# A change to a kernel

A Trainium2 kernel in Tile for eight cores. Each change is traced through the code before it is run; then its result is given, and at the end why.

## The inputs

From the reference program:

~~~python
D_MODEL = 1024
BATCH = 1
SEQ = 512
DEPTH = 2
N_EVEN = (DEPTH + 1) // 2
N_ODD = DEPTH // 2
D_FF = 2816
GRID_W = 64
Q_BLOCK = 128
ROPE_THETA = 10000.0
EPS = 1e-6
MLA_HEADS = 8
MLA_Q_RANK = 256
MLA_KV_RANK = 128
MLA_NOPE = 64
MLA_ROPE = 32
MLA_V = 64
DIFF_HEADS = 8
DIFF_HEAD = 32
AB_SIZES = (MLA_Q_RANK, MLA_KV_RANK, MLA_ROPE,
            DIFF_HEADS * 2 * DIFF_HEAD, DIFF_HEADS * 2 * DIFF_HEAD, DIFF_HEADS * 2 * DIFF_HEAD)
AB_SPLITS = [int(v) for v in np.cumsum(AB_SIZES)[:-1]]
AB_IN = int(sum(AB_SIZES))
AB_CAT = MLA_HEADS * MLA_V + DIFF_HEADS * 2 * DIFF_HEAD
C_HEADS = 16
C_KV_HEADS = 4
C_GROUPS = C_HEADS // C_KV_HEADS
C_HEAD = 64
C_SIZES = (C_HEADS * C_HEAD, C_KV_HEADS * C_HEAD, C_KV_HEADS * C_HEAD)
C_SPLITS = [int(v) for v in np.cumsum(C_SIZES)[:-1]]
C_IN = int(sum(C_SIZES))
kernel_name = "hybrid_mla_diff_axialgqa_macaron"
~~~

The reference program's inputs, by name, type and shape, before any split over the cores:

~~~text
x: bfloat16 [1, 512, 1024]
ffn1_norm: bfloat16 [2, 1024]
ffn1_w_gate: bfloat16 [2, 1024, 2816]
ffn1_w_up: bfloat16 [2, 1024, 2816]
ffn1_w_down: bfloat16 [2, 2816, 1024]
mix_norm: bfloat16 [2, 1024]
ffn2_norm: bfloat16 [2, 1024]
ffn2_w_gate: bfloat16 [2, 1024, 2816]
ffn2_w_up: bfloat16 [2, 1024, 2816]
ffn2_w_down: bfloat16 [2, 2816, 1024]
ab_w_in: bfloat16 [1, 1024, 1952]
mla_q_lora_norm: bfloat16 [1, 256]
mla_w_uq: bfloat16 [1, 256, 768]
mla_kv_lora_norm: bfloat16 [1, 128]
mla_w_ukv: bfloat16 [1, 128, 1024]
mla_q_norm: bfloat16 [1, 96]
mla_k_norm: bfloat16 [1, 96]
diff_q_norm: bfloat16 [1, 32]
diff_k_norm: bfloat16 [1, 32]
diff_lambda_q1: bfloat16 [1, 32]
diff_lambda_k1: bfloat16 [1, 32]
diff_lambda_q2: bfloat16 [1, 32]
diff_lambda_k2: bfloat16 [1, 32]
diff_subln: bfloat16 [1, 64]
ab_w_out: bfloat16 [1, 1024, 1024]
c_w_in: bfloat16 [1, 1024, 1536]
c_q_norm: bfloat16 [1, 64]
c_k_norm: bfloat16 [1, 64]
c_w_out: bfloat16 [1, 1024, 1024]
~~~

## The kernel

This version passes the check below. Parts that the changes do not touch are left out, as marked.

~~~python
import math
import numpy as np
import ml_dtypes
from concourse import mybir, bass
from concourse.kernels.custom_comms.mesh import tile_mesh_einops_device as mesh
BF = mybir.dt.bfloat16
HF = mybir.dt.float16
F32 = mybir.dt.float32
I32 = mybir.dt.int32
ACT = mybir.ActivationFunctionType
ALU = mybir.AluOpType
AX = mybir.AxisListType
GROUPS = [list(range(8))]
EPS = 1e-6
D, FF = 1024, 2816
FS = FF // 8
FCH = [(0, 128), (128, 128), (256, 96)]
NB, TB, TO = 2, 256, 32
MAGIC = 1597463007.0
def input_shard_spec():
    c8 = ("core_a", "core_b", "hbm")
    return {
# ... lines 23 to 50 left out
class Tl:
    def __init__(self, slots, make, name=''):
        self.name = name
        self.slots, self.make, self.t, self.users = slots, make, None, []
    def alloc(self):
        if self.t is None:
            self.t = self.make()
    def __getitem__(self, k):
        self.alloc()
        return self.t[k]
class Slots:
    def __init__(self, n):
        self.n, self.order = n, []
class Op:
    __slots__ = ("eng", "dur", "fn", "preds", "succs", "prio", "end", "left", "tiles", "idx", "lat", "rank")
class Program:
    def __init__(self):
        self.ops, self.last_w, self.readers = [], {}, {}
    def rec(self, eng, dur, fn, r=(), w=(), lat=0.16, rank=None, hold=()):
        op = Op()
        op.eng, op.dur, op.fn, op.lat, op.rank = eng, dur, fn, lat, rank
        op.preds, op.succs, op.idx = set(), [], len(self.ops)
        op.tiles = []
        def norm(k):
            return k if isinstance(k, tuple) else (k, None)
        for k in r:
            k = norm(k)
            self._touch(op, k[0])
            for kk, o in self.last_w.get(k[0], {}).items():
                if kk is None or k[1] is None or kk == k[1]:
                    op.preds.update(o)
            self.readers.setdefault(k[0], {}).setdefault(k[1], []).append(op)
        for k in w:
            k = norm(k)
            self._touch(op, k[0])
            lw = self.last_w.setdefault(k[0], {})
            for kk, o in lw.items():
                if kk is None or k[1] is None or kk == k[1]:
                    op.preds.update(o)
            rd = self.readers.setdefault(k[0], {})
            for kk, o in rd.items():
                if kk is None or k[1] is None or kk == k[1]:
                    op.preds.update(p for p in o if p is not op)
                    rd[kk] = []
            if k[1] is None:
                self.last_w[k[0]] = {None: [op]}
            else:
                lw[k[1]] = [op]
        op.preds.discard(op)
        for k in hold:
            self._touch(op, k)
        self.ops.append(op)
        return op
# ... lines 104 to 109 left out
    def schedule(self):
        ops = self.ops
# ... lines 112 to 118 left out
        free, avail, order = {}, {}, []
# ... lines 120 to 136 left out
        while n < len(ops):
            best = None
            for e, l in avail.items():
                c = [(x, o) for o in l for x in (est(o),) if x is not None]
                if not c:
                    continue
                t0 = min(x for x, _ in c)
                if best is None or t0 < best[0]:
                    best = (t0, c)
            if best is None:
                print([(e, [(o.idx, [k for k, t in NAMES.items() if t in o.tiles and t not in t.slots.order] if False else [(x.name, [u.idx for u in x.slots.order[len(x.slots.order) - x.slots.n].users if u.end is None]) for x in o.tiles if x not in x.slots.order and len(x.slots.order) >= x.slots.n]) for o in l]) for e, l in avail.items()])
            assert best is not None, "schedule stuck"
            t0, c = best
            x, o = min(((x, o) for x, o in c if x <= t0 + 0.03),
                       key=lambda q: (q[1].rank if q[1].rank is not None else 0, -q[1].prio, q[1].idx))
            o.end = x + o.dur
            free[o.eng] = o.end
            avail[o.eng].remove(o)
            for tl in o.tiles:
                if tl not in tl.slots.order:
                    tl.slots.order.append(tl)
            for q in o.succs:
                q.left -= 1
# ... lines 160 to 165 left out
def kernel(tc, ins, outs):
    nc = tc.nc
    out = outs[0]
    P = Program()
    rec = P.rec
# ... lines 171 to 174 left out
    ):
        pid = nc.sync.partition_id()
        slot_tab = {}
        def T(pool, shape, dt, name, bufs=None, tag=None):
            tag = tag or name
            if bufs is None:
                return Tl(None, lambda: pool.tile(shape, dt, name=name))
            if tag not in slot_tab:
                slot_tab[tag] = Slots(bufs)
            assert slot_tab[tag].n == bufs
            return Tl(slot_tab[tag], lambda: pool.tile(shape, dt, name=name, tag=tag, bufs=bufs), name)
        def const(shape, dt, name):
            return T(wp, shape, dt, name)
        def bank(shape, dt, name):
            return T(pp, shape, dt, name, 5, "bank")
        chain, nload = [], [0]
        def load(tl, sub, dst, src, us, paced=True):
            def fn():
                ld = nc.sync.dma_start(out=dst(), in_=src())
                if paced:
                    if len(chain) >= 2:
                        tc.add_manual_dep(
                            ld.ins, chain[-2],
                            mybir.DependencyInfo(mybir.DependencyClass.Sync, mybir.DependencyReason.SCHED_ONLY),
                            reason="pace")
                    chain.append(ld.ins.name)
            nload[0] += 1
            rec("SP", us, fn, w=[(tl, sub)], lat=2.0 if paced else 1.6, rank=nload[0])
        xtok = const([64, D], BF, "xtok")
        load(xtok, None, lambda: xtok[:], lambda: ins["x"][0], 0.6, False)
        ident_d = nc.inline_tensor(np.eye(128, dtype=np.float32).astype(ml_dtypes.bfloat16), name="ident_c")
        idh_d = nc.inline_tensor(np.eye(128, dtype=np.float16), name="identh_c")
        tab_d = nc.inline_tensor(_tables(), name="rope_c")
        ident = const([128, 128], BF, "ident")
        load(ident, None, lambda: ident[:], lambda: ident_d[:, :], 0.4, False)
        grow = const([51, 128], BF, "grow")
        for i, nm in enumerate(("ffn1_norm", "mix_norm", "ffn2_norm")):
            load(grow, i, lambda i=i: grow[16 * i:16 * i + 16, :],
                 lambda nm=nm: ins[nm].rearrange("l (c p) -> (l c) p", p=128), 0.4, False)
        load(grow, 3, lambda: grow[48:50, :], lambda: ins["mla_q_lora_norm"][0].rearrange("(c p) -> c p", p=128), 0.4, False)
        load(grow, 4, lambda: grow[50:51, :], lambda: ins["mla_kv_lora_norm"][:, :], 0.4, False)
        W = {}
        def load_ffn(nm, l, paced=True):
            g = const([128, 8, FS], BF, f"wg_{nm}_{l}")
            u = const([128, 8, FS], BF, f"wu_{nm}_{l}")
            d = const([128, 3, D], BF, f"wd_{nm}_{l}")
            gs = ins[f"{nm}_w_gate"][l].rearrange("(c p) f -> p c f", p=128)
            us = ins[f"{nm}_w_up"][l].rearrange("(c p) f -> p c f", p=128)
            for h in range(2):
                load(g, h, lambda h=h: g[:, 4 * h:4 * h + 4], lambda h=h: gs[:, 4 * h:4 * h + 4], 1.1, paced)
                load(u, h, lambda h=h: u[:, 4 * h:4 * h + 4], lambda h=h: us[:, 4 * h:4 * h + 4], 1.1, paced)
            ds = ins[f"{nm}_w_down"][l]
            load(d, 0, lambda: d[:, 0:2], lambda: ds[0:256].rearrange("(k p) n -> p k n", p=128), 1.5, paced)
            load(d, 1, lambda: d[0:96, 2], lambda: ds[256:352], 0.6, paced)
            W[nm, l] = (g, u, d)
        load_ffn("ffn1", 0, False)
        idh = const([128, 128], HF, "idh")
        load(idh, None, lambda: idh[:], lambda: idh_d[:, :], 0.4, False)
        tab = const([128, 6, 4, 32], F32, "tab")
        load(tab, None, lambda: tab[:], lambda: tab_d[:, :, :, :], 1.2)
        gb = const([128, 320], BF, "gb")
        for i, (nm, lo, hi, o) in enumerate((
            ("diff_q_norm", 0, 32, 0), ("diff_q_norm", 0, 32, 32), ("diff_k_norm", 0, 32, 64), ("diff_k_norm", 0, 32, 96),
            ("mla_k_norm", 64, 96, 128), ("mla_k_norm", 0, 64, 160), ("mla_q_norm", 64, 96, 224), ("mla_q_norm", 0, 64, 256),
        )):
            load(gb, i, lambda o=o, n=hi - lo: gb[:, o:o + n],
                 lambda nm=nm, lo=lo, hi=hi: ins[nm][0, lo:hi].partition_broadcast(128), 0.4, False)
        subl = const([128, 64], BF, "subl")
        load(subl, None, lambda: subl[:], lambda: ins["diff_subln"][0].partition_broadcast(128), 0.4, False)
        lamv = const([128, 4, 32], BF, "lamv")
        for i, nm in enumerate(("diff_lambda_q1", "diff_lambda_k1", "diff_lambda_q2", "diff_lambda_k2")):
            load(lamv, i, lambda i=i: lamv[:, i], lambda nm=nm: ins[nm][0].partition_broadcast(128), 0.4, False)
        wab = const([128, 8, 224], BF, "wab")
        wlat = const([128, 8, 384], BF, "wlat")
        ab = ins["ab_w_in"][0].rearrange("(c p) n -> p c n", p=128)
        load(wlat, None, lambda: wlat[:], lambda: ab[:, :, 0:384], 2.4)
        load(wab, 0, lambda: wab[:, :, 0:64], lambda: ab[:, :, bass.ds(1440 + pid * 64, 64)], 0.8)
        load(wab, 1, lambda: wab[:, :, 64:128], lambda: ab[:, :, bass.ds(416 + pid * 64, 64)], 0.8)
        load(wab, 2, lambda: wab[:, :, 128:192], lambda: ab[:, :, bass.ds(928 + pid * 64, 64)], 0.8)
        load(wab, 3, lambda: wab[:, :, 192:224], lambda: ab[:, :, 384:416], 0.7)
        wuq = const([128, 2, 96], BF, "wuq")
        uq = ins["mla_w_uq"][0].rearrange("(c p) n -> p c n", p=128)
        load(wuq, 0, lambda: wuq[:, :, 0:32], lambda: uq[:, :, 64:96], 0.4)
        load(wuq, 1, lambda: wuq[:, :, 32:96], lambda: uq[:, :, 0:64], 0.4)
        wukv = const([128, 128], BF, "wukv")
        load(wukv, None, lambda: wukv[:], lambda: ins["mla_w_ukv"][0], 0.4)
        wabo = const([128, D], BF, "wabo")
        load(wabo, 0, lambda: wabo[0:64], lambda: ins["ab_w_out"][0, bass.ds(pid * 64, 64), :], 0.5)
        load(wabo, 1, lambda: wabo[64:128], lambda: ins["ab_w_out"][0, bass.ds(512 + pid * 64, 64), :], 0.5)
        load_ffn("ffn2", 0)
        load_ffn("ffn1", 1)
        gc = const([128, 192], BF, "gc")
        for i, (o, nm) in enumerate(((0, "c_q_norm"), (64, "c_q_norm"), (128, "c_k_norm"))):
            load(gc, i, lambda o=o: gc[:, o:o + 64], lambda nm=nm: ins[nm][0].partition_broadcast(128), 0.4)
        wc = const([128, 8, 256], BF, "wc")
        cw = ins["c_w_in"][0].rearrange("(c p) n -> p c n", p=128)
        load(wc, 0, lambda: wc[:, :, 0:64], lambda: cw[:, :, bass.ds(1280 + (pid // 2) * 64, 64)], 0.8)
        load(wc, 1, lambda: wc[:, :, 64:192], lambda: cw[:, :, bass.ds(pid * 128, 128)], 0.8)
        load(wc, 2, lambda: wc[:, :, 192:256], lambda: cw[:, :, bass.ds(1024 + (pid // 2) * 64, 64)], 0.8)
        wco = const([128, D], BF, "wco")
        load(wco, None, lambda: wco[:], lambda: ins["c_w_out"][0], 0.8)
        load_ffn("ffn2", 1)
        def pe(cols, fn, r, w, hold=()):
            rec("PE", cols / 1950.0, fn, r, w, lat=0.2, hold=hold)
        def act(n, fn, r, w, ps=True):
            rec("ACT", (0.055 if ps else 0.1) + n / 1200.0, fn, r, w, lat=0.16)
        def dve(n, fn, r, w, ps=True):
            rec("DVE", (0.07 if ps else 0.065) + n / 960.0, fn, r, w, lat=0.16)
        V = nc.vector
        warm = const([128, 1], F32, "warm")
# ... lines 285 to 288 left out
        def st_tile(shape, dt, name):
            return T(pp, shape, dt, name, 1, "st")
# ... lines 291 to 293 left out
        dve(51, lambda: V.tensor_copy(gall[:], gps[:]), [gps], [gall])
        def gain(nm, l):
            i = ("ffn1_norm", "mix_norm", "ffn2_norm").index(nm)
            return lambda: gall[:, 16 * i + 8 * l:16 * i + 8 * l + 8]
# ... lines 298 to 307 left out
        X = [const([128, 8, TO], F32, f"X{b}") for b in range(NB)]
# ... lines 309 to 314 left out
        act(256, lambda: nc.scalar.copy(X[1][:], xps[:, :, TO:2 * TO]), [xps], [X[1]])
        def norm_own(b, g):
            x = X[b]
            sq = T(ap, [128, 8, TO], HF, "sq", 2)
            act(256, lambda: nc.scalar.activation(sq[:], x[:], ACT.Square, scale=1.0 / 32), [x], [sq], False)
            st = st_tile([128, TO], F32, "stn")
            def stat():
                for c in range(8):
                    nc.tensor.matmul(st[:], ones[:], sq[:, c, :], start=c == 0, stop=c == 7)
            pe(400, stat, [ones, sq], [st])
            xg = T(ap, [128, 8, TO], F32, "xg", 2)
            dve(256, lambda: V.tensor_tensor(xg[:], x[:], g().unsqueeze(2).to_broadcast([128, 8, TO]), op=ALU.mult), [x, gall], [xg], False)
            ms = T(ap, [128, TO], F32, "ms", 2)
            dve(TO, lambda: V.tensor_scalar(ms[:], st[:], EPS, None, op0=ALU.add), [st], [ms])
            y = rsqrt(ms, [128, TO], "n")
            xn = T(ap, [128, 8, TO], HF, "xn", 3)
            dve(256, lambda: V.tensor_tensor(xn[:], xg[:], y[:].unsqueeze(1).to_broadcast([128, 8, TO]), op=ALU.mult), [xg, y], [xn], False)
            return xn
        def gather(xn, name="ev", nch=8, bufs=3):
            ev = T(ap, [128, nch, 8, TO], HF, name, bufs)
            rec("Pool", 0.9 + 1.46 * nch / 8,
                lambda: mesh(tc, ev[:], xn[:], repeat="R p c t -> S p c R t", replica_groups=GROUPS), [xn], [ev], lat=0.2)
            return ev, (lambda: ev[:].rearrange("p c r t -> p c (r t)"))
        def reduce_add(b, part, scale):
            f = T(ap, [128, 8, TO], HF, "f", 2)
            rec("Pool", 0.9 + 2.92,
                lambda: mesh(tc, f[:], part[:], reduce="R p S c t -> S p c t", op=ALU.add, replica_groups=GROUPS), [part], [f], lat=0.2)
            dve(256, lambda: V.scalar_tensor_tensor(X[b][:], f[:], scale, X[b][:], op0=ALU.mult, op1=ALU.add), [f, X[b]], [X[b]], False)
        def evac_part(part, ps, j):
            def views():
                return (part[:, :, 2 * j:2 * j + 2, :].rearrange("p s c t -> p c s t"),
                        ps[:].rearrange("p c (s t) -> p c s t", t=TO))
            if j % 2 == 0:
                act(512, lambda: nc.scalar.copy(*views()), [ps], [(part, j)])
            else:
                dve(512, lambda: V.tensor_copy(*views()), [ps], [(part, j)])
        def ffn(nm, l, xin):
            xt, xT = xin
            wg, wu, wd = W[nm, l]
            aT = T(ap, [128, 3, TB], HF, "aT", 2)
            for k, (f0, fn) in enumerate(FCH):
                gp, up = bank([128, TB], F32, "gp"), bank([128, TB], F32, "up")
                def mm(ps, w, f0=f0, fn=fn):
                    for c in range(8):
                        nc.tensor.matmul(ps[0:fn, :], w[:, c, f0:f0 + fn], xT()[:, c, :], start=c == 0, stop=c == 7)
                pe(2048, lambda gp=gp, mm=mm: mm(gp, wg), [wg, xt], [gp], [up])
                pe(2048, lambda up=up, mm=mm: mm(up, wu), [wu, xt], [up])
                th = T(ap, [128, TB], F32, "th", 6)
                act(TB, lambda th=th, gp=gp, fn=fn: nc.scalar.activation(th[0:fn], gp[0:fn], ACT.Tanh, scale=0.5), [gp], [th])
                dve(TB, lambda th=th, gp=gp, fn=fn: V.scalar_tensor_tensor(
                    th[0:fn], th[0:fn], 1.0, gp[0:fn], op0=ALU.add, op1=ALU.mult), [th, gp], [th])
                dve(TB, lambda th=th, up=up, fn=fn, k=k: V.scalar_tensor_tensor(
                    aT[0:fn, k, :], th[0:fn], 1.0 / 16, up[0:fn], op0=ALU.mult, op1=ALU.mult), [th, up], [(aT, k)])
            part = T(ap, [128, 8, 8, TO], HF, "part", 3)
            for j in range(4):
                ps = bank([128, 2, TB], F32, "yps")
                def mm(j=j, ps=ps):
                    for h in range(2):
                        c = 2 * j + h
                        for k, (f0, fn) in enumerate(FCH):
                            nc.tensor.matmul(ps[:, h, :], wd[0:fn, k, c * 128:(c + 1) * 128], aT[0:fn, k, :],
                                             start=k == 0, stop=k == 2)
                pe(6 * TB, mm, [wd, aT], [ps])
                evac_part(part, ps, j)
            return part
        def project_out(oT, w):
            part = T(ap, [128, 8, 8, TO], HF, "part", 3)
            for j in range(4):
                ps = bank([128, 2, TB], F32, "yps")
                def mm(j=j, ps=ps):
                    for h in range(2):
                        c = 2 * j + h
                        nc.tensor.matmul(ps[:, h, :], w[:, c * 128:(c + 1) * 128], oT[:], start=True, stop=True)
                pe(2 * TB, mm, [w, oT], [ps])
                evac_part(part, ps, j)
            return part
# ... lines 391 to 412 left out
        def build_tables(name, gain_t, nseg, kinds):
            n = nseg * 32
            GC, GS = const([128, 4, n], F32, name + "C"), const([128, 4, n], F32, name + "S")
            for i, (a, b, sc, kind) in enumerate(kinds):
                k = b - a
                for q in range(4):
                    def views(q=q, a=a, b=b):
                        return (gain_t[:, a * 32:b * 32].rearrange("p (s j) -> p s j", j=32),
                                GC[:, q, a * 32:b * 32].rearrange("p (s j) -> p s j", j=32),
                                GS[:, q, a * 32:b * 32].rearrange("p (s j) -> p s j", j=32))
                    if kind is None:
                        def f(views=views, sc=sc):
                            g, oc, os_ = views()
                            V.tensor_scalar(oc, g, sc, None, op0=ALU.mult)
                        dve(k * 32, f, [gain_t], [(GC, (i, q))], False)
                        dve(k * 32, lambda views=views: V.memset(views()[2], 0.0), [], [(GS, (i, q))], False)
                        continue
                    def fc(views=views, sc=sc, q=q, k=k, kind=kind):
                        g, oc, os_ = views()
                        V.scalar_tensor_tensor(oc, g, sc, tab[:, 2 * kind, q, :].unsqueeze(1).to_broadcast([128, k, 32]),
                                               op0=ALU.mult, op1=ALU.mult)
                    dve(k * 32, fc, [gain_t, tab], [(GC, (i, q))], False)
                    for h in range(2):
                        def fs(views=views, sc=sc, q=q, k=k, kind=kind, h=h):
                            g, oc, os_ = views()
                            s = tab[:, 2 * kind + 1, q, 16 * h:16 * h + 16].unsqueeze(1).to_broadcast([128, k, 16])
                            V.scalar_tensor_tensor(os_[:, :, 16 * h:16 * h + 16], g[:, :, 16 - 16 * h:32 - 16 * h], sc, s,
                                                   op0=ALU.mult, op1=ALU.mult)
                        dve(k * 16, fs, [gain_t, tab], [(GS, (i, q, h))], False)
            return GC, GS
        def rope_norm(zs, zb, nseg, q0, groups, weps, GC, GS, outs_):
# ... lines 444 to 475 left out
            for a in range(2):
                for (cost, fn, w) in outs_(a):
                    dve(cost, lambda a=a, fn=fn: fn(t1s[a], y), [t1s[a], y], [w], False)
        ev = [gather(norm_own(b, gain("ffn1_norm", 0))) for b in range(NB)]
        def ffn_stage(nm, l, ev, next_gain, next_fn=None):
            nxt = []
            for b in range(NB):
                part = ffn(nm, l, ev[b])
                reduce_add(b, part, 4.0)
                if next_gain is not None:
                    xn = norm_own(b, next_gain)
                    e = gather(xn)
                    nxt.append((e, next_fn(b, xn)) if next_fn else e)
            return nxt
        lat_w = 1.0 / 16
        def latents(b, xn):
            lp = bank([128, 3, TO], F32, "lp")
            def mm():
                for m in range(3):
                    for c in range(8):
                        nc.tensor.matmul(lp[:, m, :], wlat[:, c, m * 128:(m + 1) * 128], xn[:, c, :], start=c == 0, stop=c == 7)
# ... lines 497 to 510 left out
            y = rsqrt(ms, [128, 2, TO], "l")
            ln = T(ap, [128, 3, TO], HF, "ln", 2)
            dve(64, lambda: V.tensor_tensor(ln[:, 0:2], lg[:, 0:2], y[:, 0:1].to_broadcast([128, 2, TO]), op=ALU.mult), [lg, y], [(ln, 0)], False)
            dve(32, lambda: V.tensor_tensor(ln[:, 2:3], lg[:, 2:3], y[:, 1:2], op=ALU.mult), [lg, y], [(ln, 1)], False)
            return gather(ln, "lev", 3, 2)
        evl = ffn_stage("ffn1", 0, ev, gain("mix_norm", 0), latents)
        sm = (1.0 / 96) ** 0.5
        r32, r96 = 32 ** 0.5, 96 ** 0.5
        GC, GS = build_tables("ab", gb, 10, [
            (0, 2, r32 * 32 ** -0.5, 0), (2, 4, r32, 0), (4, 5, r96, 0), (5, 7, r96, None), (7, 8, r96 * sm, 0), (8, 10, r96 * sm, None)])
        weps = const([128, 6], F32, "weps")
        dve(4, lambda: V.memset(weps[:, 0:4], 32 * EPS), [], [(weps, 0)], False)
# ... lines 523 to 529 left out
        dve(1, lambda: V.scalar_tensor_tensor(nlam[:], lame[:, 1:2], -lam_init, lame[:, 0:1], op0=ALU.add, op1=ALU.subtract), [lame], [nlam], False)
        dve(64, lambda: V.tensor_scalar(sublf[:], subl[:], 1.0 - lam_init, None, op0=ALU.mult), [subl], [sublf], False)
        V0 = const([128, 4, 128], HF, "V0")
        qm, km = const([96, 512], HF, "qm"), const([96, 512], HF, "km")
        dqT, dkT = const([64, 512], HF, "dqT"), const([64, 512], HF, "dkT")
        for b in range(NB):
            (xt, xT), (lt, lT) = evl[b]
            zs = []
            for a in range(2):
                z = bank([128, 448], F32, "z")
                tk = slice(a * 128, (a + 1) * 128)
                def mm1(z=z, tk=tk, xT=xT):
                    for c in range(8):
                        nc.tensor.matmul(z[:, 0:224], xT()[:, c, tk], wab[:, c, :], start=c == 0, stop=c == 7)
                def mm2(z=z, tk=tk, lT=lT):
                    nc.tensor.matmul(z[:, 224:288], lT()[:, 2, tk], wukv[:, 0:64], start=True, stop=True)
                    for c in range(2):
                        nc.tensor.matmul(z[:, 288:384], lT()[:, c, tk], wuq[:, c, :], start=c == 0, stop=c == 1)
                    nc.tensor.matmul(z[:, 384:448], lT()[:, 2, tk], wukv[:, 64:128], start=True, stop=True)
                pe(8 * 224, mm1, [xt, wab], [z])
                pe(420, mm2, [lt, wuq, wukv], [z])
                act(128, lambda z=z, q=2 * b + a: nc.scalar.copy(V0[:, q, 0:64], z[:, 384:448]), [z], [(V0, (b, a, 0))])
                act(128, lambda z=z, q=2 * b + a: nc.scalar.copy(V0[:, q, 64:128], z[:, 0:64]), [z], [(V0, (b, a, 1))])
                zs.append(z)
            qk = T(ap, [128, 2, 320], HF, "qk", 2)
            def outs_(a, qk=qk):
                def g1(t1, y):
                    V.tensor_tensor(qk[:, a, 0:128].rearrange("p (g j) -> p g j", j=32), t1[:, 0:128].rearrange("p (g j) -> p g j", j=32),
                                    y[:, a, 0:4].unsqueeze(2).to_broadcast([128, 4, 32]), op=ALU.mult)
                def g2(t1, y):
                    V.tensor_tensor(qk[:, a, 128:320].rearrange("p (g j) -> p g j", j=96), t1[:, 128:320].rearrange("p (g j) -> p g j", j=96),
                                    y[:, a, 4:6].unsqueeze(2).to_broadcast([128, 2, 96]), op=ALU.mult)
                return [(128, g1, (qk, (a, 0))), (192, g2, (qk, (a, 1)))]
            rope_norm(zs, 64, 10, 2 * b, [(0, 4, 1), (4, 2, 3)], weps, GC, GS, outs_)
            for a in range(2):
                q = 2 * b + a
                tp = bank([128, 4, 128], HF, "tp")
                def tr(tp=tp, qk=qk, a=a):
# ... lines 568 to 570 left out
                    nc.tensor.transpose(tp[0:96, 3, :], qk[:, a, 224:320], idh[:])
                pe(512, tr, [(qk, (a, 0)), (qk, (a, 1)), idh], [tp])
                cs = slice(q * 128, (q + 1) * 128)
                dve(128, lambda tp=tp, cs=cs: V.tensor_copy(dqT[:, cs], tp[0:64, 0, :]), [tp], [(dqT, q)])
                act(128, lambda tp=tp, cs=cs: nc.scalar.copy(dkT[:, cs], tp[0:64, 1, :]), [tp], [(dkT, q)])
                dve(128, lambda tp=tp, cs=cs: V.tensor_copy(km[:, cs], tp[0:96, 2, :]), [tp], [(km, q)])
                act(128, lambda tp=tp, cs=cs: nc.scalar.copy(qm[:, cs], tp[0:96, 3, :]), [tp], [(qm, q)])
        ev = []
        for b in range(NB):
            oT = T(ap, [128, TB], HF, "oT", 2)
            for a in range(2):
                q = 2 * b + a
                cs = slice(q * 128, (q + 1) * 128)
                ot = T(ap, [128, 128], HF, "ot", 4)
                rc = T(ap, [128, 3], F32, "rc", 4)
                o, rs = softmax_pv((qm, q), km, lambda cs=cs: qm[:, cs], lambda: km[:], V0, 0)
# ... lines 587 to 601 left out
                dve(64, lambda ot=ot, d=d, y=y: V.scalar_tensor_tensor(ot[:, 64:128], d[:], y[:], sublf[:], op0=ALU.mult, op1=ALU.mult),
                    [d, y, sublf], [(ot, 1)], False)
                tp = bank([128, 128], HF, "otp")
                pe(128, lambda tp=tp, ot=ot: nc.tensor.transpose(tp[:], ot[:], idh[:]), [ot, idh], [tp])
                act(128, lambda oT=oT, tp=tp, a=a: nc.scalar.copy(oT[:, a * 128:(a + 1) * 128], tp[:]), [tp], [(oT, a)])
            part = project_out(oT, wabo)
            reduce_add(b, part, 1.0)
            ev.append(gather(norm_own(b, gain("ffn2_norm", 0))))
        ev = ffn_stage("ffn2", 0, ev, gain("ffn1_norm", 1))
        ev = ffn_stage("ffn1", 1, ev, gain("mix_norm", 1))
        GC2, GS2 = build_tables("c", gc, 6, [
            (0, 1, 1.0, 1), (1, 2, 1.0, 2), (2, 3, 1.0, 1), (3, 4, 1.0, 2), (4, 5, 8.0, 1), (5, 6, 8.0, 2)])
        weps2 = const([128, 3], F32, "weps2")
        dve(3, lambda: V.memset(weps2[:], 64 * EPS), [], [weps2], False)
        V1 = const([128, 4, 64], HF, "V1")
        cqT, ckT = const([128, 512], HF, "cqT"), const([128, 512], HF, "ckT")
        for b in range(NB):
            xt, xT = ev[b]
            zs = []
            for a in range(2):
                z = bank([128, 256], F32, "zc")
                tk = slice(a * 128, (a + 1) * 128)
                def mm(z=z, tk=tk, xT=xT):
                    for c in range(8):
                        nc.tensor.matmul(z[:], xT()[:, c, tk], wc[:, c, :], start=c == 0, stop=c == 7)
                pe(2048, mm, [xt, wc], [z])
                act(64, lambda z=z, q=2 * b + a: nc.scalar.copy(V1[:, q, :], z[:, 0:64]), [z], [(V1, (b, a))])
                zs.append(z)
            qk = T(ap, [128, 2, 320], HF, "qk", 2)
            def outs_(a, qk=qk):
                def g1(t1, y):
                    V.tensor_tensor(qk[:, a, 0:128].rearrange("p (g j) -> p g j", j=64), t1[:, 0:128].rearrange("p (g j) -> p g j", j=64),
                                    y[:, a, 0:2].unsqueeze(2).to_broadcast([128, 2, 64]), op=ALU.mult)
                def g2(t1, y):
                    V.tensor_scalar(qk[:, a, 128:256].rearrange("p (g j) -> p g j", j=64),
                                    t1[:, 128:192].unsqueeze(1).to_broadcast([128, 2, 64]), y[:, a, 2:3], None, op0=ALU.mult)
                return [(128, g1, (qk, (a, 0))), (128, g2, (qk, (a, 1)))]
            rope_norm(zs, 64, 6, 2 * b, [(0, 3, 2)], weps2, GC2, GS2, outs_)
            for a in range(2):
# ... lines 641 to 643 left out
                def tr(tp=tp, qk=qk, a=a):
                    nc.tensor.transpose(tp[:, 0, :], qk[:, a, 0:128], idh[:])
                    nc.tensor.transpose(tp[:, 1, :], qk[:, a, 128:256], idh[:])
                pe(256, tr, [(qk, (a, 0)), (qk, (a, 1)), idh], [tp])
                dve(128, lambda tp=tp, cs=cs: V.tensor_copy(cqT[:, cs], tp[:, 0, :]), [tp], [(cqT, q)])
                act(128, lambda tp=tp, cs=cs: nc.scalar.copy(ckT[:, cs], tp[:, 1, :]), [tp], [(ckT, q)])
        ev = []
        for b in range(NB):
            oT = T(ap, [128, TB], HF, "oT", 2)
            for a in range(2):
                q = 2 * b + a
                cs = slice(q * 128, (q + 1) * 128)
                ot = T(ap, [128, 128], HF, "ot", 4)
                rc = T(ap, [128, 3], F32, "rc", 4)
                for h in range(2):
# ... lines 659 to 661 left out
                    act(64, lambda ot=ot, o=o, rc=rc, h=h, hp=hp: nc.scalar.activation(ot[:, hp], o[:], ACT.Copy, scale=rc[:, h:h + 1]),
                        [o, (rc, h)], [(ot, h)])
                tp = bank([128, 128], HF, "otp")
                pe(128, lambda tp=tp, ot=ot: nc.tensor.transpose(tp[:], ot[:], idh[:]), [ot, idh], [tp])
                act(128, lambda oT=oT, tp=tp, a=a: nc.scalar.copy(oT[:, a * 128:(a + 1) * 128], tp[:]), [tp], [(oT, a)])
            part = project_out(oT, wco)
            reduce_add(b, part, 1.0)
            ev.append(gather(norm_own(b, gain("ffn2_norm", 1))))
        ffn_stage("ffn2", 1, ev, None)
        for b in range(NB):
            xb = T(ap, [128, 8, TO], BF, "xb", 2)
            dve(256, lambda b=b, xb=xb: V.tensor_copy(xb[:], X[b][:]), [X[b]], [xb], False)
            tp = bank([128, 2, 128], BF, "outp")
            def tr(tp=tp, xb=xb):
                for c in range(8):
                    h = c // 2
                    nc.tensor.transpose(tp[32 * h:32 * h + 32, c % 2, :], xb[:, c, :], ident[:], tile_position=(0, 32 * h))
            pe(1024, tr, [xb, ident], [tp])
            fin = T(ap, [128, 256], BF, "fin", 2)
# ... lines 681 to 688 left out
        order = P.schedule()
        E_ = mybir.EngineType
# ... lines 691 to 696 left out
~~~

## The check

Each version is built for the chip and then run in the instruction-level simulator with its race detector on. The run must end, and the outputs must be finite and agree with the reference within bounds. A version can fail by a data race, a semaphore race, a deadlock, NaN or inf, wrong values, a read of memory that it has not written, or a refusal by the build. The simulator fills memory that was never written with NaN and refuses most reads of bytes that still belong to an earlier tile. Tile gives a tile its slot at its first write; tiles of one tag take their slots in the order in which the code first writes them, while other ready work may be reordered; a deadlock over slots is found when the kernel is built.

## Change 1, to the kernel above

~~~diff
--- before.py
+++ after.py
@@ -66,10 +66,11 @@
 class Program:
     def __init__(self):
         self.ops, self.last_w, self.readers = [], {}, {}
-    def rec(self, eng, dur, fn, r=(), w=(), lat=0.16, rank=None, hold=()):
+        self.phase = 0
+    def rec(self, eng, dur, fn, r=(), w=(), lat=0.16, rank=None, hold=(), after=()):
         op = Op()
-        op.eng, op.dur, op.fn, op.lat, op.rank = eng, dur, fn, lat, rank
-        op.preds, op.succs, op.idx = set(), [], len(self.ops)
+        op.eng, op.dur, op.fn, op.lat, op.rank = eng, dur, fn, lat, self.phase if rank is None else rank
+        op.preds, op.succs, op.idx = set(after), [], len(self.ops)
         op.tiles = []
         def norm(k):
             return k if isinstance(k, tuple) else (k, None)
@@ -143,12 +144,10 @@
                 t0 = min(x for x, _ in c)
                 if best is None or t0 < best[0]:
                     best = (t0, c)
-            if best is None:
-                print([(e, [(o.idx, [k for k, t in NAMES.items() if t in o.tiles and t not in t.slots.order] if False else [(x.name, [u.idx for u in x.slots.order[len(x.slots.order) - x.slots.n].users if u.end is None]) for x in o.tiles if x not in x.slots.order and len(x.slots.order) >= x.slots.n]) for o in l]) for e, l in avail.items()])
             assert best is not None, "schedule stuck"
             t0, c = best
             x, o = min(((x, o) for x, o in c if x <= t0 + 0.03),
-                       key=lambda q: (q[1].rank if q[1].rank is not None else 0, -q[1].prio, q[1].idx))
+                       key=lambda q: (q[1].rank, -q[1].prio, q[1].idx))
             o.end = x + o.dur
             free[o.eng] = o.end
             avail[o.eng].remove(o)
@@ -187,95 +186,56 @@
             return T(wp, shape, dt, name)
         def bank(shape, dt, name):
             return T(pp, shape, dt, name, 5, "bank")
-        chain, nload = [], [0]
-        def load(tl, sub, dst, src, us, paced=True):
+        marks, mark_ops, nload, wait = {}, {}, [0], [None]
+        def load(tl, sub, dst, src, us):
+            key, wait[0] = wait[0], None
             def fn():
                 ld = nc.sync.dma_start(out=dst(), in_=src())
-                if paced:
-                    if len(chain) >= 2:
-                        tc.add_manual_dep(
-                            ld.ins, chain[-2],
-                            mybir.DependencyInfo(mybir.DependencyClass.Sync, mybir.DependencyReason.SCHED_ONLY),
-                            reason="pace")
-                    chain.append(ld.ins.name)
+                if key is not None:
+                    tc.add_manual_dep(
+                        ld.ins, marks[key],
+                        mybir.DependencyInfo(mybir.DependencyClass.Sync, mybir.DependencyReason.SCHED_ONLY),
+                        reason="load")
             nload[0] += 1
-            rec("SP", us, fn, w=[(tl, sub)], lat=2.0 if paced else 1.6, rank=nload[0])
+            rec("SP", us, fn, w=[(tl, sub)], lat=1.6, rank=nload[0], after=() if key is None else (mark_ops[key],))
+        def loads_after(key):
+            wait[0] = key
         xtok = const([64, D], BF, "xtok")
-        load(xtok, None, lambda: xtok[:], lambda: ins["x"][0], 0.6, False)
+        load(xtok, None, lambda: xtok[:], lambda: ins["x"][0], 0.6)
         ident_d = nc.inline_tensor(np.eye(128, dtype=np.float32).astype(ml_dtypes.bfloat16), name="ident_c")
         idh_d = nc.inline_tensor(np.eye(128, dtype=np.float16), name="identh_c")
         tab_d = nc.inline_tensor(_tables(), name="rope_c")
         ident = const([128, 128], BF, "ident")
-        load(ident, None, lambda: ident[:], lambda: ident_d[:, :], 0.4, False)
+        load(ident, None, lambda: ident[:], lambda: ident_d[:, :], 0.4)
         grow = const([51, 128], BF, "grow")
         for i, nm in enumerate(("ffn1_norm", "mix_norm", "ffn2_norm")):
             load(grow, i, lambda i=i: grow[16 * i:16 * i + 16, :],
-                 lambda nm=nm: ins[nm].rearrange("l (c p) -> (l c) p", p=128), 0.4, False)
-        load(grow, 3, lambda: grow[48:50, :], lambda: ins["mla_q_lora_norm"][0].rearrange("(c p) -> c p", p=128), 0.4, False)
-        load(grow, 4, lambda: grow[50:51, :], lambda: ins["mla_kv_lora_norm"][:, :], 0.4, False)
+                 lambda nm=nm: ins[nm].rearrange("l (c p) -> (l c) p", p=128), 0.4)
+        load(grow, 3, lambda: grow[48:50, :], lambda: ins["mla_q_lora_norm"][0].rearrange("(c p) -> c p", p=128), 0.4)
+        load(grow, 4, lambda: grow[50:51, :], lambda: ins["mla_kv_lora_norm"][:, :], 0.4)
         W = {}
-        def load_ffn(nm, l, paced=True):
+        def load_ffn(nm, l):
             g = const([128, 8, FS], BF, f"wg_{nm}_{l}")
             u = const([128, 8, FS], BF, f"wu_{nm}_{l}")
             d = const([128, 3, D], BF, f"wd_{nm}_{l}")
             gs = ins[f"{nm}_w_gate"][l].rearrange("(c p) f -> p c f", p=128)
             us = ins[f"{nm}_w_up"][l].rearrange("(c p) f -> p c f", p=128)
             for h in range(2):
-                load(g, h, lambda h=h: g[:, 4 * h:4 * h + 4], lambda h=h: gs[:, 4 * h:4 * h + 4], 1.1, paced)
-                load(u, h, lambda h=h: u[:, 4 * h:4 * h + 4], lambda h=h: us[:, 4 * h:4 * h + 4], 1.1, paced)
+                load(g, h, lambda h=h: g[:, 4 * h:4 * h + 4], lambda h=h: gs[:, 4 * h:4 * h + 4], 1.1)
+                load(u, h, lambda h=h: u[:, 4 * h:4 * h + 4], lambda h=h: us[:, 4 * h:4 * h + 4], 1.1)
+            W[nm, l] = (g, u, d)
+        def load_down(nm, l):
+            d = W[nm, l][2]
             ds = ins[f"{nm}_w_down"][l]
-            load(d, 0, lambda: d[:, 0:2], lambda: ds[0:256].rearrange("(k p) n -> p k n", p=128), 1.5, paced)
-            load(d, 1, lambda: d[0:96, 2], lambda: ds[256:352], 0.6, paced)
-            W[nm, l] = (g, u, d)
-        load_ffn("ffn1", 0, False)
-        idh = const([128, 128], HF, "idh")
-        load(idh, None, lambda: idh[:], lambda: idh_d[:, :], 0.4, False)
-        tab = const([128, 6, 4, 32], F32, "tab")
-        load(tab, None, lambda: tab[:], lambda: tab_d[:, :, :, :], 1.2)
-        gb = const([128, 320], BF, "gb")
-        for i, (nm, lo, hi, o) in enumerate((
-            ("diff_q_norm", 0, 32, 0), ("diff_q_norm", 0, 32, 32), ("diff_k_norm", 0, 32, 64), ("diff_k_norm", 0, 32, 96),
-            ("mla_k_norm", 64, 96, 128), ("mla_k_norm", 0, 64, 160), ("mla_q_norm", 64, 96, 224), ("mla_q_norm", 0, 64, 256),
-        )):
-            load(gb, i, lambda o=o, n=hi - lo: gb[:, o:o + n],
-                 lambda nm=nm, lo=lo, hi=hi: ins[nm][0, lo:hi].partition_broadcast(128), 0.4, False)
-        subl = const([128, 64], BF, "subl")
-        load(subl, None, lambda: subl[:], lambda: ins["diff_subln"][0].partition_broadcast(128), 0.4, False)
-        lamv = const([128, 4, 32], BF, "lamv")
-        for i, nm in enumerate(("diff_lambda_q1", "diff_lambda_k1", "diff_lambda_q2", "diff_lambda_k2")):
-            load(lamv, i, lambda i=i: lamv[:, i], lambda nm=nm: ins[nm][0].partition_broadcast(128), 0.4, False)
-        wab = const([128, 8, 224], BF, "wab")
-        wlat = const([128, 8, 384], BF, "wlat")
-        ab = ins["ab_w_in"][0].rearrange("(c p) n -> p c n", p=128)
-        load(wlat, None, lambda: wlat[:], lambda: ab[:, :, 0:384], 2.4)
-        load(wab, 0, lambda: wab[:, :, 0:64], lambda: ab[:, :, bass.ds(1440 + pid * 64, 64)], 0.8)
-        load(wab, 1, lambda: wab[:, :, 64:128], lambda: ab[:, :, bass.ds(416 + pid * 64, 64)], 0.8)
-        load(wab, 2, lambda: wab[:, :, 128:192], lambda: ab[:, :, bass.ds(928 + pid * 64, 64)], 0.8)
-        load(wab, 3, lambda: wab[:, :, 192:224], lambda: ab[:, :, 384:416], 0.7)
-        wuq = const([128, 2, 96], BF, "wuq")
-        uq = ins["mla_w_uq"][0].rearrange("(c p) n -> p c n", p=128)
-        load(wuq, 0, lambda: wuq[:, :, 0:32], lambda: uq[:, :, 64:96], 0.4)
-        load(wuq, 1, lambda: wuq[:, :, 32:96], lambda: uq[:, :, 0:64], 0.4)
-        wukv = const([128, 128], BF, "wukv")
-        load(wukv, None, lambda: wukv[:], lambda: ins["mla_w_ukv"][0], 0.4)
-        wabo = const([128, D], BF, "wabo")
-        load(wabo, 0, lambda: wabo[0:64], lambda: ins["ab_w_out"][0, bass.ds(pid * 64, 64), :], 0.5)
-        load(wabo, 1, lambda: wabo[64:128], lambda: ins["ab_w_out"][0, bass.ds(512 + pid * 64, 64), :], 0.5)
-        load_ffn("ffn2", 0)
-        load_ffn("ffn1", 1)
-        gc = const([128, 192], BF, "gc")
-        for i, (o, nm) in enumerate(((0, "c_q_norm"), (64, "c_q_norm"), (128, "c_k_norm"))):
-            load(gc, i, lambda o=o: gc[:, o:o + 64], lambda nm=nm: ins[nm][0].partition_broadcast(128), 0.4)
-        wc = const([128, 8, 256], BF, "wc")
-        cw = ins["c_w_in"][0].rearrange("(c p) n -> p c n", p=128)
-        load(wc, 0, lambda: wc[:, :, 0:64], lambda: cw[:, :, bass.ds(1280 + (pid // 2) * 64, 64)], 0.8)
-        load(wc, 1, lambda: wc[:, :, 64:192], lambda: cw[:, :, bass.ds(pid * 128, 128)], 0.8)
-        load(wc, 2, lambda: wc[:, :, 192:256], lambda: cw[:, :, bass.ds(1024 + (pid // 2) * 64, 64)], 0.8)
-        wco = const([128, D], BF, "wco")
-        load(wco, None, lambda: wco[:], lambda: ins["c_w_out"][0], 0.8)
-        load_ffn("ffn2", 1)
-        def pe(cols, fn, r, w, hold=()):
-            rec("PE", cols / 1950.0, fn, r, w, lat=0.2, hold=hold)
+            load(d, 0, lambda: d[:, 0:2], lambda: ds[0:256].rearrange("(k p) n -> p k n", p=128), 1.5)
+            load(d, 1, lambda: d[0:96, 2], lambda: ds[256:352], 0.6)
+        load_ffn("ffn1", 0)
+        def pe(cols, fn, r, w, hold=(), key=None):
+            def marked():
+                marks[key] = fn().ins.name
+            op = rec("PE", cols / 1950.0, fn if key is None else marked, r, w, lat=0.2, hold=hold)
+            if key is not None:
+                mark_ops[key] = op
         def act(n, fn, r, w, ps=True):
             rec("ACT", (0.055 if ps else 0.1) + n / 1200.0, fn, r, w, lat=0.16)
         def dve(n, fn, r, w, ps=True):
@@ -348,7 +308,7 @@
                 act(512, lambda: nc.scalar.copy(*views()), [ps], [(part, j)])
             else:
                 dve(512, lambda: V.tensor_copy(*views()), [ps], [(part, j)])
-        def ffn(nm, l, xin):
+        def ffn(nm, l, xin, key=None, after=None):
             xt, xT = xin
             wg, wu, wd = W[nm, l]
             aT = T(ap, [128, 3, TB], HF, "aT", 2)
@@ -356,8 +316,11 @@
                 gp, up = bank([128, TB], F32, "gp"), bank([128, TB], F32, "up")
                 def mm(ps, w, f0=f0, fn=fn):
                     for c in range(8):
-                        nc.tensor.matmul(ps[0:fn, :], w[:, c, f0:f0 + fn], xT()[:, c, :], start=c == 0, stop=c == 7)
-                pe(2048, lambda gp=gp, mm=mm: mm(gp, wg), [wg, xt], [gp], [up])
+                        i = nc.tensor.matmul(ps[0:fn, :], w[:, c, f0:f0 + fn], xT()[:, c, :], start=c == 0, stop=c == 7)
+                    return i
+                pe(2048, lambda gp=gp, mm=mm: mm(gp, wg), [wg, xt], [gp], [up], key=key if k == 0 else None)
+                if k == 0 and after is not None:
+                    after()
                 pe(2048, lambda up=up, mm=mm: mm(up, wu), [wu, xt], [up])
                 th = T(ap, [128, TB], F32, "th", 6)
                 act(TB, lambda th=th, gp=gp, fn=fn: nc.scalar.activation(th[0:fn], gp[0:fn], ACT.Tanh, scale=0.5), [gp], [th])
@@ -476,11 +439,15 @@
             for a in range(2):
                 for (cost, fn, w) in outs_(a):
                     dve(cost, lambda a=a, fn=fn: fn(t1s[a], y), [t1s[a], y], [w], False)
-        ev = [gather(norm_own(b, gain("ffn1_norm", 0))) for b in range(NB)]
-        def ffn_stage(nm, l, ev, next_gain, next_fn=None):
+        ev = []
+        for b in range(NB):
+            P.phase = b
+            ev.append(gather(norm_own(b, gain("ffn1_norm", 0))))
+        def ffn_stage(nm, l, ev, next_gain, next_fn=None, phase=0, after=None):
             nxt = []
             for b in range(NB):
-                part = ffn(nm, l, ev[b])
+                P.phase = phase + b
+                part = ffn(nm, l, ev[b], (nm, l, b), after if b == 0 else None)
                 reduce_add(b, part, 4.0)
                 if next_gain is not None:
                     xn = norm_own(b, next_gain)
@@ -513,9 +480,43 @@
             dve(64, lambda: V.tensor_tensor(ln[:, 0:2], lg[:, 0:2], y[:, 0:1].to_broadcast([128, 2, TO]), op=ALU.mult), [lg, y], [(ln, 0)], False)
             dve(32, lambda: V.tensor_tensor(ln[:, 2:3], lg[:, 2:3], y[:, 1:2], op=ALU.mult), [lg, y], [(ln, 1)], False)
             return gather(ln, "lev", 3, 2)
-        evl = ffn_stage("ffn1", 0, ev, gain("mix_norm", 0), latents)
+        idh = const([128, 128], HF, "idh")
+        tab = const([128, 6, 4, 32], F32, "tab")
+        gb = const([128, 320], BF, "gb")
+        subl = const([128, 64], BF, "subl")
+        lamv = const([128, 4, 32], BF, "lamv")
+        wab = const([128, 8, 224], BF, "wab")
+        wlat = const([128, 8, 384], BF, "wlat")
+        wuq = const([128, 2, 96], BF, "wuq")
+        wukv = const([128, 128], BF, "wukv")
+        def early_loads():
+            loads_after(("ffn1", 0, 0))
+            load_down("ffn1", 0)
+            load(idh, None, lambda: idh[:], lambda: idh_d[:, :], 0.4)
+            load(tab, None, lambda: tab[:], lambda: tab_d[:, :, :, :], 1.2)
+            for i, (nm, lo, hi, o) in enumerate((
+                ("diff_q_norm", 0, 32, 0), ("diff_q_norm", 0, 32, 32), ("diff_k_norm", 0, 32, 64), ("diff_k_norm", 0, 32, 96),
+                ("mla_k_norm", 64, 96, 128), ("mla_k_norm", 0, 64, 160), ("mla_q_norm", 64, 96, 224), ("mla_q_norm", 0, 64, 256),
+            )):
+                load(gb, i, lambda o=o, n=hi - lo: gb[:, o:o + n],
+                     lambda nm=nm, lo=lo, hi=hi: ins[nm][0, lo:hi].partition_broadcast(128), 0.4)
+            load(subl, None, lambda: subl[:], lambda: ins["diff_subln"][0].partition_broadcast(128), 0.4)
+            for i, nm in enumerate(("diff_lambda_q1", "diff_lambda_k1", "diff_lambda_q2", "diff_lambda_k2")):
+                load(lamv, i, lambda i=i: lamv[:, i], lambda nm=nm: ins[nm][0].partition_broadcast(128), 0.4)
+            ab = ins["ab_w_in"][0].rearrange("(c p) n -> p c n", p=128)
+            load(wlat, None, lambda: wlat[:], lambda: ab[:, :, 0:384], 2.4)
+            load(wab, 0, lambda: wab[:, :, 0:64], lambda: ab[:, :, bass.ds(1440 + pid * 64, 64)], 0.8)
+            load(wab, 1, lambda: wab[:, :, 64:128], lambda: ab[:, :, bass.ds(416 + pid * 64, 64)], 0.8)
+            load(wab, 2, lambda: wab[:, :, 128:192], lambda: ab[:, :, bass.ds(928 + pid * 64, 64)], 0.8)
+            load(wab, 3, lambda: wab[:, :, 192:224], lambda: ab[:, :, 384:416], 0.7)
+            uq = ins["mla_w_uq"][0].rearrange("(c p) n -> p c n", p=128)
+            load(wuq, 0, lambda: wuq[:, :, 0:32], lambda: uq[:, :, 64:96], 0.4)
+            load(wuq, 1, lambda: wuq[:, :, 32:96], lambda: uq[:, :, 0:64], 0.4)
+            load(wukv, None, lambda: wukv[:], lambda: ins["mla_w_ukv"][0], 0.4)
+        evl = ffn_stage("ffn1", 0, ev, gain("mix_norm", 0), latents, 10, early_loads)
         sm = (1.0 / 96) ** 0.5
         r32, r96 = 32 ** 0.5, 96 ** 0.5
+        P.phase = 15
         GC, GS = build_tables("ab", gb, 10, [
             (0, 2, r32 * 32 ** -0.5, 0), (2, 4, r32, 0), (4, 5, r96, 0), (5, 7, r96, None), (7, 8, r96 * sm, 0), (8, 10, r96 * sm, None)])
         weps = const([128, 6], F32, "weps")
@@ -533,6 +534,7 @@
         qm, km = const([96, 512], HF, "qm"), const([96, 512], HF, "km")
         dqT, dkT = const([64, 512], HF, "dqT"), const([64, 512], HF, "dkT")
         for b in range(NB):
+            P.phase = 20 + b
             (xt, xT), (lt, lT) = evl[b]
             zs = []
             for a in range(2):
@@ -540,13 +542,14 @@
                 tk = slice(a * 128, (a + 1) * 128)
                 def mm1(z=z, tk=tk, xT=xT):
                     for c in range(8):
-                        nc.tensor.matmul(z[:, 0:224], xT()[:, c, tk], wab[:, c, :], start=c == 0, stop=c == 7)
+                        i = nc.tensor.matmul(z[:, 0:224], xT()[:, c, tk], wab[:, c, :], start=c == 0, stop=c == 7)
+                    return i
                 def mm2(z=z, tk=tk, lT=lT):
                     nc.tensor.matmul(z[:, 224:288], lT()[:, 2, tk], wukv[:, 0:64], start=True, stop=True)
                     for c in range(2):
                         nc.tensor.matmul(z[:, 288:384], lT()[:, c, tk], wuq[:, c, :], start=c == 0, stop=c == 1)
                     nc.tensor.matmul(z[:, 384:448], lT()[:, 2, tk], wukv[:, 64:128], start=True, stop=True)
-                pe(8 * 224, mm1, [xt, wab], [z])
+                pe(8 * 224, mm1, [xt, wab], [z], key=("even", b, a))
                 pe(420, mm2, [lt, wuq, wukv], [z])
                 act(128, lambda z=z, q=2 * b + a: nc.scalar.copy(V0[:, q, 0:64], z[:, 384:448]), [z], [(V0, (b, a, 0))])
                 act(128, lambda z=z, q=2 * b + a: nc.scalar.copy(V0[:, q, 64:128], z[:, 0:64]), [z], [(V0, (b, a, 1))])
@@ -575,8 +578,27 @@
                 act(128, lambda tp=tp, cs=cs: nc.scalar.copy(dkT[:, cs], tp[0:64, 1, :]), [tp], [(dkT, q)])
                 dve(128, lambda tp=tp, cs=cs: V.tensor_copy(km[:, cs], tp[0:96, 2, :]), [tp], [(km, q)])
                 act(128, lambda tp=tp, cs=cs: nc.scalar.copy(qm[:, cs], tp[0:96, 3, :]), [tp], [(qm, q)])
+        loads_after(("even", 1, 0))
+        wabo = const([128, D], BF, "wabo")
+        load(wabo, 0, lambda: wabo[0:64], lambda: ins["ab_w_out"][0, bass.ds(pid * 64, 64), :], 0.5)
+        load(wabo, 1, lambda: wabo[64:128], lambda: ins["ab_w_out"][0, bass.ds(512 + pid * 64, 64), :], 0.5)
+        load_ffn("ffn2", 0)
+        load_down("ffn2", 0)
+        load_ffn("ffn1", 1)
+        load_down("ffn1", 1)
+        gc = const([128, 192], BF, "gc")
+        for i, (o, nm) in enumerate(((0, "c_q_norm"), (64, "c_q_norm"), (128, "c_k_norm"))):
+            load(gc, i, lambda o=o: gc[:, o:o + 64], lambda nm=nm: ins[nm][0].partition_broadcast(128), 0.4)
+        wc = const([128, 8, 256], BF, "wc")
+        cw = ins["c_w_in"][0].rearrange("(c p) n -> p c n", p=128)
+        load(wc, 0, lambda: wc[:, :, 0:64], lambda: cw[:, :, bass.ds(1280 + (pid // 2) * 64, 64)], 0.8)
+        load(wc, 1, lambda: wc[:, :, 64:192], lambda: cw[:, :, bass.ds(pid * 128, 128)], 0.8)
+        load(wc, 2, lambda: wc[:, :, 192:256], lambda: cw[:, :, bass.ds(1024 + (pid // 2) * 64, 64)], 0.8)
+        wco = const([128, D], BF, "wco")
+        load(wco, None, lambda: wco[:], lambda: ins["c_w_out"][0], 0.8)
         ev = []
         for b in range(NB):
+            P.phase = 22 + b
             oT = T(ap, [128, TB], HF, "oT", 2)
             for a in range(2):
                 q = 2 * b + a
@@ -607,8 +629,9 @@
             part = project_out(oT, wabo)
             reduce_add(b, part, 1.0)
             ev.append(gather(norm_own(b, gain("ffn2_norm", 0))))
-        ev = ffn_stage("ffn2", 0, ev, gain("ffn1_norm", 1))
-        ev = ffn_stage("ffn1", 1, ev, gain("mix_norm", 1))
+        ev = ffn_stage("ffn2", 0, ev, gain("ffn1_norm", 1), phase=30)
+        ev = ffn_stage("ffn1", 1, ev, gain("mix_norm", 1), phase=40)
+        P.phase = 45
         GC2, GS2 = build_tables("c", gc, 6, [
             (0, 1, 1.0, 1), (1, 2, 1.0, 2), (2, 3, 1.0, 1), (3, 4, 1.0, 2), (4, 5, 8.0, 1), (5, 6, 8.0, 2)])
         weps2 = const([128, 3], F32, "weps2")
@@ -616,6 +639,7 @@
         V1 = const([128, 4, 64], HF, "V1")
         cqT, ckT = const([128, 512], HF, "cqT"), const([128, 512], HF, "ckT")
         for b in range(NB):
+            P.phase = 50 + b
             xt, xT = ev[b]
             zs = []
             for a in range(2):
@@ -623,8 +647,9 @@
                 tk = slice(a * 128, (a + 1) * 128)
                 def mm(z=z, tk=tk, xT=xT):
                     for c in range(8):
-                        nc.tensor.matmul(z[:], xT()[:, c, tk], wc[:, c, :], start=c == 0, stop=c == 7)
-                pe(2048, mm, [xt, wc], [z])
+                        i = nc.tensor.matmul(z[:], xT()[:, c, tk], wc[:, c, :], start=c == 0, stop=c == 7)
+                    return i
+                pe(2048, mm, [xt, wc], [z], key=("odd", b, a))
                 act(64, lambda z=z, q=2 * b + a: nc.scalar.copy(V1[:, q, :], z[:, 0:64]), [z], [(V1, (b, a))])
                 zs.append(z)
             qk = T(ap, [128, 2, 320], HF, "qk", 2)
@@ -647,8 +672,12 @@
                 pe(256, tr, [(qk, (a, 0)), (qk, (a, 1)), idh], [tp])
                 dve(128, lambda tp=tp, cs=cs: V.tensor_copy(cqT[:, cs], tp[:, 0, :]), [tp], [(cqT, q)])
                 act(128, lambda tp=tp, cs=cs: nc.scalar.copy(ckT[:, cs], tp[:, 1, :]), [tp], [(ckT, q)])
+        loads_after(("odd", 1, 0))
+        load_ffn("ffn2", 1)
+        load_down("ffn2", 1)
         ev = []
         for b in range(NB):
+            P.phase = 52 + b
             oT = T(ap, [128, TB], HF, "oT", 2)
             for a in range(2):
                 q = 2 * b + a
@@ -667,8 +696,9 @@
             part = project_out(oT, wco)
             reduce_add(b, part, 1.0)
             ev.append(gather(norm_own(b, gain("ffn2_norm", 1))))
-        ffn_stage("ffn2", 1, ev, None)
+        ffn_stage("ffn2", 1, ev, None, phase=60)
         for b in range(NB):
+            P.phase = 70 + b
             xb = T(ap, [128, 8, TO], BF, "xb", 2)
             dve(256, lambda b=b, xb=xb: V.tensor_copy(xb[:], X[b][:]), [X[b]], [xb], False)
             tp = bank([128, 2, 128], BF, "outp")
~~~

### Trace

1. The hunks, in diff order.
- `Program`: adds `self.phase`; `rec` gets `after`; the rank defaults to the phase; `op.preds` starts as `set(after)`.
- `schedule`: the debug print goes; the sort key uses `q[1].rank` directly.
- `load`: drops `paced` and `chain`; adds `marks`, `mark_ops`, a one-shot `wait[0]` and `loads_after`.
- `load_ffn` loses its down half, which becomes `load_down`; most const loads move later.
- `pe` gets `key`; `ffn` gets `key` and `after`, and its inner `mm` returns the last matmul.
- The first gathers and `ffn_stage` set `P.phase`; `early_loads` holds the ffn1 layer 0 down weights and the even-layer weights.
- `mm1` (even) and `mm` (odd) return their last matmul, with keys `("even", b, a)` and `("odd", b, a)`.
- The wabo, ffn2/0, ffn1/1, gc, wc and wco loads move to after the even projection; the ffn2/1 loads move to after the odd projection.
- Phase numbers 15 to 71 appear before the remaining blocks. No tile shape, tag or buffer count changes.

2. Can `rank` be None in the new sort? `op.rank` is `self.phase if rank is None else rank`, with phase 0 at first; loads pass `nload[0]`, which starts at 1. Every rank is an integer, so tuple comparison works. `NAMES` was used only in the removed print.

3. Is each `after` operation a legal predecessor? `load` passes `(mark_ops[key],)`. For the first use, `ffn` calls `pe(..., key=key if k == 0 else None)` and only then `after()`. `ffn_stage` passes `(nm, l, b)`, here `("ffn1", 0, 0)`, the string that `loads_after` names. `pe` stores the value of `rec`, which ends in `return op`. The gate operation therefore has the smaller index. For `("even", 1, 0)` both trips of the even loop have been recorded, and for `("odd", 1, 0)` likewise. No KeyError arises. `succs` is empty in `rec`, so it must be filled from `preds` in the left-out part of `schedule`; those lines are not shown, but ordinary predecessors go through the same set.

4. Does `marks[key]` exist when the load's thunk runs? `marked` runs `fn()` and stores `.ins.name`; the load is emitted only after its predecessor has been picked. For the gate, `fn` is `lambda gp=gp, mm=mm: mm(gp, wg)`, and `mm` ends in `return i`, with `i` from c = 7. `mm1` and the odd `mm` return in the same way. The ffn keys with b = 1 and the other layers also reach a returning `mm`. No marked function returns None. The `.ins` attribute is taken from a matmul result where the old code took it from a DMA result; the code shows no separate type for engine results, so a small uncertainty remains.

5. Which way does the manual dependency point? The old call was `tc.add_manual_dep(ld.ins, chain[-2], ...)` with an earlier instruction's name second. The new one is `ld.ins, marks[key]`, again with the earlier instruction second. A Sync edge from a PE instruction to a DMA issued on SP makes the issuing sequencer wait; the Trainium skill states in its DMA page that any semaphore wait is made on the issuing sequencer before dispatch.

6. Could that wait close a cycle on the SP queue? The gate of b = 0 needs the wg loads and the gathered x, none of which waits for a mark. Behind the waiting load `d[:, 0:2]` may sit idh, tab, wlat and the rest; the first gate needs none of them. `("even", 1, 0)` needs xt and wab; the wab loads have a lower rank than wabo and carry no mark themselves: at most they sit behind the load that waits for the earlier mark. `("odd", 1, 0)` needs wc, which may sit behind the wabo load but not behind the ffn2/1 load. Order of marks: gate, then even, then odd, each satisfied without the loads that follow it. Emission is topological, so no cycle appears.

7. Do unmarked loads escape the wait? `key, wait[0] = wait[0], None` gives only the first load after `loads_after` the predecessor. The second, `d[0:96, 2]`, has no predecessor and may be chosen earlier, unless a left-out line of `schedule` keeps SP in rank order. Its destination is a const tile with `Tl(None, ...)`, its own name and no shared slot. An earlier write there overwrites nothing. This weakens the pacing, not the values.

8. Removing `chain` removes these waits: each paced load on the load two before it. Did any protect bytes? Each destination is a distinct const tile or a distinct range of one; gb ranges are 0:32, 32:64, 64:96, 96:128, 128:160, 160:224, 224:256 and 256:320. The reason argument was `"pace"`. Readers still have their own RAW edges through `last_w`, and Tile makes the semaphores.

9. Does a reader get recorded before its moved writer, which would leave it no RAW edge?
- wd of ffn1/0: written in `after()` at k = 0, read at `pe(6 * TB, mm, [wd, aT], [ps])`, recorded after all three k trips. `W` gets the tuple in `load_ffn`, before `wg, wu, wd = W[nm, l]`.
- wlat: its writer is recorded in `after()` in b = 0; `latents` is called after `ffn` returns.
- tab, gb, subl, lamv: the readers begin at `build_tables("ab", ...)`, after `evl`.
- wab, wuq, wukv and idh in printed code: even loop.
- wabo: `project_out(oT, wabo)`, after its loads. ffn2/0 and ffn1/1: both halves precede their stages. gc, wc and wco precede `build_tables("c", ...)`. ffn2/1 is loaded before the final stage.
Python names: `latents` and `build_tables` refer to wlat and tab as enclosing variables, assigned before the calls. The early transposes that are printed use `ident`; x_transpose is left out, its input xtok is BF and ident is the BF identity, so nothing printed needs idh there.

10. Partial writes: `d[0:96, 2]` leaves partitions 96 to 127 unwritten, while the down matmul reads `wd[0:fn, k, ...]` with fn = 96 at k = 2. The wabo halves 0:64 and 64:128 cover it. wab columns 0:64, 64:128, 128:192 and 192:224 cover 224; wc covers 256.

11. Do the new ranks allow a stuck schedule or a slot deadlock? Rank alters only the choice among operations for which `est` is not None. Bank has five slots. Gate operations take gp and hold up together, so two chunks hold four and each can finish. The two z of b = 0 and two of b = 1 hold four, one remains, and z is released through SBUF temporaries. ev has three: ffn b0, ffn b1, mixer b0; mixer b1 takes the slot of ffn b0 after its last gate or up matmul, which does not depend on mixer b1. part has three, each freed by its mesh. Lower phases now go first among nearly equal starts, which favours finishing held tiles. softmax_pv, rope_norm and `est` are left out, so an exact bank count there cannot be formed.

12. Does up, held but first written later, upset Tile's slot order? A bank tile X chosen between gate and up may be written first and take a free slot. `schedule` counts up among the bank's tiles from the gate on, so a slot likely remains for up, and X does not need to wait on up.

13. Collectives: Pool operations may be reordered by phase, but the recorded program has the same durations and ranks on all eight cores; pid enters only DMA offsets. The order is equal everywhere.

14. Weighing: tile shapes, arithmetic and matmul flags are unchanged; only load timing and priority move. The riskiest new access is the load of wd ffn1/0 from inside `ffn`, closed by `if k == 0 and after is not None: after()` standing before `pe(6 * TB, mm, [wd, aT], [ps])`. What remains is a schedule that gets stuck through unseen slots, or the matmul's `.ins`. The forecast is a pass.

Verdict before the run: it passes the check (chance of passing: 84 in 100).

### Result

The version passed the check.

## Why change 1 passed

A near version read memory that it had not written, or went out of bounds:

~~~text
concourse.bass_interp.WorkerFailure: Worker process crashed during simulation: 1 (exit code 1), 2 (exit code 1), 3 (exit code 1), 4 (exit code 1), 5 (exit code 1), 6 (exit code 1), 7 (exit code 1), 8 (exit code 1)
Worker 1 raised RuntimeError: Attempt to read data for sbuf tensor wd_ffn1_0_208 (id: 31) accessed memory that's uninitialized
(The other workers' errors are in this exception's `raised`, and on stderr.)
~~~

From that version to this one:

~~~diff
--- before.py
+++ after.py
@@ -309,5 +309,5 @@
             else:
                 dve(512, lambda: V.tensor_copy(*views()), [ps], [(part, j)])
-        def ffn(nm, l, xin, key=None):
+        def ffn(nm, l, xin, key=None, after=None):
             xt, xT = xin
             wg, wu, wd = W[nm, l]
@@ -320,4 +320,6 @@
                     return i
                 pe(2048, lambda gp=gp, mm=mm: mm(gp, wg), [wg, xt], [gp], [up], key=key if k == 0 else None)
+                if k == 0 and after is not None:
+                    after()
                 pe(2048, lambda up=up, mm=mm: mm(up, wu), [wu, xt], [up])
                 th = T(ap, [128, TB], F32, "th", 6)
@@ -446,7 +448,5 @@
             for b in range(NB):
                 P.phase = phase + b
-                part = ffn(nm, l, ev[b], key=(nm, l, b))
-                if b == 0 and after is not None:
-                    after()
+                part = ffn(nm, l, ev[b], (nm, l, b), after if b == 0 else None)
                 reduce_add(b, part, 4.0)
                 if next_gain is not None:
~~~

The place most easily broken is the order in which operations are recorded. `rec` gives a reader its write-to-read edge from `self.last_w` only as it stands when the reader is recorded, so a load recorded after its reader gives that reader no predecessor. Change 1 moves the down-weight load of ffn1 layer 0 out of `load_ffn` into `early_loads`, which must come after the gate operation because `mark_ops[key]` has to exist. The window is therefore after the marked gate `pe` and before `pe(6 * TB, mm, [wd, aT], [ps])`. In `ffn` the lines `if k == 0 and after is not None:` and `after()` stand inside it.

The near version called `after()` in `ffn_stage`, once `part = ffn(nm, l, ev[b], key=(nm, l, b))` had returned. By then the four `yps` operations of b = 0 were recorded, with no edge to the load. The load's first piece became a successor of those reads through `readers`; `rd[kk] = []` then emptied that list, so the second piece got no edge to them at all. The matmuls were emitted before the first piece, and the message names `wd_ffn1_0_208` as uninitialized. wlat, the other tile needed soon, is read in `latents`, called after `ffn` returns in both versions. The rule comes from the code; the message confirms it.

On a chip. No chip run of this version is shown, and a pass in the simulator leaves that open.

The trace in hindsight. The forecast was right. Step 9 decided it, with step 3 for the other edge of the window: it placed the `wd` writer at k = 0, before the down matmuls are recorded. Step 14 named that same access as the riskiest. No step that bears on the verdict is false. Two details are wrong: step 3 calls the key a string, though it is a tuple, and step 9 speaks of printed early transposes that use `ident`, though the only printed transpose with `ident` is that of the output. The pass settles the doubt in step 4 about `.ins` on a matmul result, and the fear of a stuck schedule in steps 11 and 14. Steps 3 and 7 rested on left-out lines of `schedule`, and step 11 left the bank count open because `est`, `softmax_pv` and `rope_norm` are not printed.

To carry over. When loads are moved later in a kernel whose recorder derives edges from the writers seen so far, check for each moved load that it is recorded before its first reader and after any operation it waits on.
